# A change to a kernel

A Trainium2 kernel in raw Bass. Each change is traced through the code before it is run; then its result is given, and at the end why.

## The inputs

From the reference program:

~~~python
D_MODEL = 1024
BATCH = 1
SEQ = 512
DEPTH = 2
DEC_BATCH = 8
DEC_SEQ = 4
PAST_LEN = 4096
PAGE_SIZE = 128
D_MIX = 2 * D_MODEL
D_CONV = D_MIX // 2
D_SSD = D_MIX - D_CONV
SSD_HEAD_DIM = 64
SSD_HEADS = D_SSD // SSD_HEAD_DIM
SSD_GROUPS = 2
SSD_HEADS_PER_GROUP = SSD_HEADS // SSD_GROUPS
SSD_STATE = 128
SSD_CONV = 4
SSD_CHUNK = 128
SHORT_CONV = 3
D_XBC = D_SSD + 2 * SSD_GROUPS * SSD_STATE
D_IN_PROJ = 3 * D_CONV + D_SSD + D_XBC + SSD_HEADS
D_FF = 2816
N_EXPERTS = 8
TOP_K = 2
D_FF_EXPERT = D_FF // TOP_K
N_DENSE = (DEPTH + 1) // 2
N_MOE = DEPTH // 2
EPS = 1e-6
kernel_name = 'hymba_style_shortconv_ssd_hybrid_step'
~~~

The reference program's inputs, by name, type and shape:

~~~text
x_prompt: float32 [1, 512, 1024]
x_sample: float32 [8, 4, 1024]
c_prompt: float32 [1, 1024]
c_sample: float32 [8, 1024]
state_conva: float32 [2, 8, 2, 1024]
state_convb: float32 [2, 8, 3, 1536]
state_ssm: float32 [2, 8, 16, 64, 128]
ada_w: float32 [2, 1024, 6144]
ada_b: float32 [2, 6144]
norm_pre_mix: float32 [2, 1024]
norm_post_mix: float32 [2, 1024]
norm_pre_ffn: float32 [2, 1024]
norm_post_ffn: float32 [2, 1024]
w_in: float32 [2, 1024, 5648]
w_out: float32 [2, 2048, 1024]
conva_w: float32 [2, 3, 1024]
convb_w: float32 [2, 4, 1536]
convb_b: float32 [2, 1536]
dt_bias: float32 [2, 16]
a_log: float32 [2, 16]
d_skip: float32 [2, 16]
ssd_norm: float32 [2, 1024]
ffd_w_gate: float32 [1, 1024, 2816]
ffd_w_up: float32 [1, 1024, 2816]
ffd_w_down: float32 [1, 2816, 1024]
moe_router: float32 [1, 1024, 8]
moe_w_gate: float32 [1, 8, 1024, 1408]
moe_w_up: float32 [1, 8, 1024, 1408]
moe_w_down: float32 [1, 8, 1408, 1024]
~~~

## The kernel

This version passes the check below. Parts that the changes do not touch are left out, as marked.

~~~python
from contextlib import ExitStack
import numpy as np
import concourse.bass as bass
from concourse import mybir
ALU = mybir.AluOpType
ACT = mybir.ActivationFunctionType
F32 = mybir.dt.float32
F32R = mybir.dt.float32r
AX_X = mybir.AxisListType.X
P = 128
D = 1024
KT = D // P
SEQ = 512
NB, TS = 8, 4
NS = NB * TS
T = SEQ + NS
HALF = T // 2
DEPTH = 2
HEADS, HD, NST = 16, 64, 128
GROUPS = 2
GH = HEADS // GROUPS
GT = KT // GROUPS
CH = 128
NCH = SEQ // CH
XBC = 12
FT = 11
NE = 8
NEXP = (2, NE)
CAP = P
MAXU = (2 * T + NE * (CAP - 1)) // CAP
SLAB = KT * P
SLABMAX = FT * P
# ... lines 33 to 37 left out
SUPT = 4 * SUP
EARLY, GAP = 0, 3
def columns(*fields):
    at, out = 0, {}
# ... lines 42 to 50 left out
N_XBC, N_MIX, N_GU, N_DOWN = XBC, 4 * KT, 2 * FT, KT
EP = (N_GU + N_DOWN) // 2
# ... lines 53 to 81 stand in the diff
    def step(self, ins):
        ins.then_inc(self.sem, 1)
        self.n += 1
# ... lines 85 to 90 left out
    def leave(self, outer, times):
        base, n, each = outer
        assert self.n == each, (self.n, each)
        self.base, self.n = base, n + times * each
# ... lines 95 to 101 stand in the diff
            return where.enter_context(nc.sbuf_tensor(name, shape, dt))
        def sem(name):
            return ctx.enter_context(nc.semaphore(name))
# ... lines 105 to 107 left out
        whi = sb("whi", [P, 2, SLABMAX], F32R)
        wlo = sb("wlo", [P, 2, SLABMAX], F32R)
        with ExitStack() as conditioning:
            modT = sb("modT", [P, SUPT, 32], F32, conditioning)
        tables = sb("tables", [P, 2 * SLAB])
# ... lines 113 to 126 left out
        wreg = sb("wreg", [P, 6480])
# ... lines 128 to 138 left out
            nar_hi = sb("nar_hi", [P, KT * HEADS], F32R, narrow)
            nar_lo = sb("nar_lo", [P, KT * HEADS], F32R, narrow)
        with ExitStack() as experts:
            hid_hi = sb("hid_hi", [P, FT, T], F32R, experts)
# ... lines 143 to 149 stand in the diff
            yu = sb("yu", [P, D], F32, routed)
# ... lines 151 to 156 stand in the diff
            before_c = sb("before_c", [P, NCH + 2, NE], F32, routed)
# ... lines 158 to 168 stand in the diff
        ps = ctx.enter_context(nc.psum_tensor("ps", [P, 8, 512], F32))
        def con(name):
# ... lines 171 to 175 left out
        def view(buf, at, *shape):
            v = buf[:, at:at + int(np.prod(shape))]
            if len(shape) == 2:
                v = v.rearrange("p (a b) -> p a b", a=shape[0])
            if len(shape) == 3:
                v = v.rearrange("p (a b c) -> p a b c", a=shape[0], b=shape[1])
            return v
# ... lines 183 to 186 left out
        def over(v, n):
            return v.unsqueeze(len(v.shape)).broadcast_to([*v.shape, n])
        ident, tri, ones = con("ident"), con("tri"), con("ones").to_broadcast([P, P])
# ... lines 190 to 199 left out
        S = view(xreg, 2048, GROUPS, GH * HD)
# ... lines 201 to 240 left out
        sq = view(wreg, 0, KT, T)
        rstd = view(wreg, KT * T, T)
# ... lines 243 to 259 stand in the diff
            return ring[:, g % RING, 0:kn * ns * P].rearrange("p (k s c) -> p k s c", k=kn, s=ns)
        pr = view(tables, 1024, 5, NE)
# ... lines 262 to 265 left out
        PRIME = 2
        params_in, x_in = sem("params_in"), sem("x_in")
        raw_landed = [sem("raw_landed0"), sem("raw_landed1")]
        hi_split = sem("hi_split")
        lo_split = sem("lo_split")
        slabs_used = sem("slabs_used")
# ... lines 272 to 278 left out
        x_ready = sem("x_ready")
        act_steps, dve_steps = sem("act_steps"), sem("dve_steps")
        narhi_ready, nar_ready, nar_done, nar_taken = (sem("narhi_ready"), sem("nar_ready"), sem("nar_done"),
                                                       sem("nar_taken"))
# ... lines 283 to 300 left out
        y_out, staged, units_free = sem("y_out"), sem("staged"), sem("units_free")
# ... lines 302 to 318 stand in the diff
                                                     sem("smp_taken"))
        FIRST, USES = [], []
        pair = 0
        for L in range(DEPTH):
# ... lines 323 to 342 left out
        LAST_ORDER = (NCH, *range(NCH))
        @block.sync
        def _(sp):
# ... lines 346 to 354 left out
            for L in range(DEPTH):
                first = FIRST[L]
# ... lines 357 to 362 left out
                def expert(u, e):
                    with sp.Fori(0, FT) as j:
                        load_pair(u * EP + j + first["exp"], lambda s: w_gu0[e, j * 2 + s], SLAB)
                    with sp.Fori(0, N_DOWN // 2) as j:
                        load_pair(u * EP + j + (FT + first["exp"]), lambda s: w_dn0[e, j * 2 + s], SLABMAX)
                if L == 0:
# ... lines 369 to 402 stand in the diff
                    sp.dma_start(y_rows[n], yu[:, :]).then_inc(y_last, 16)
# ... lines 404 to 410 stand in the diff
            def ada_load(M, ks):
                for k in ks:
                    to, landed, _ = ada_slot(M, k)
                    if M != EARLY:
                        pool.wait_ge(ada_used, KT * M + k - ADA_RING + 1)
                    pool.dma_start(to.rearrange("p (n c) -> p n c", n=SUP),
                                   w_ada[SUP * M:SUP * (M + 1), k].rearrange("n p c -> p n c")).then_inc(landed, 16)
            ada_load(EARLY, range(KT))
            for L in range(DEPTH):
# ... lines 420 to 468 left out
                if L == 0:
                    pool.wait_ge(slabs_used, FIRST[0]["outB"] * 2 + PRIME)
                    ada_load(GAP, range(KT))
                pool.wait_ge(windows_out, 64 * (L + 1))
# ... lines 473 to 509 stand in the diff
            def hi(m, s, cols, where=None):
                src, landed, value = where or (raw[:, s, :], raw_landed[s], m * 16 + 16)
                act.wait_ge(landed, value)
                act.wait_ge(slabs_used, m * 2 + (s + 1))
                nc.scalar.copy(whi[:, s, 0:cols], src[:, 0:cols]).then_inc(hi_split, 1)
            def used(m, s):
                act.wait_ge(slabs_used, m * 2 + (s + 1 + PRIME))
            def load_silu():
                st.step(nc.scalar.activation(warm[:, :], con("eps"), ACT.Silu))
                st.settle()
# ... lines 520 to 550 left out
            for L in range(DEPTH):
# ... lines 552 to 673 left out
                else:
                    for c in range(NCH + 1):
                        rows = CH if c < NCH else NS
                        act.wait_ge(tok_turned, c + 1)
                        nc.scalar.copy(htok[0:rows, c, :].rearrange("p (a b) -> p a b", a=2),
                                       ps[0:rows, 2 * (c % 2):2 * (c % 2) + 2, :]).then_inc(rows_ready, 1)
                        if c == 0:
                            act.wait_ge(router_x, 1)
# ... lines 682 to 688 stand in the diff
                    def gate(u, c):
                        n = min(2, FT - 2 * c) * CAP
                        act.wait_ge(grp_used, u * NGRP + (RING + min(2 * c + 2, NGRP)))
                        act.wait_ge(made, u * NCHUNK + (c + NCHUNK - 1))
# ... lines 693 to 695 left out
                    def hid_upper(u, c):
                        n = min(2, FT - 2 * c) * CAP
                        act.wait_ge(hid_turned, u * NCHUNK + (c + 3))
                        nc.scalar.copy(hid_r_hi[:, 2 * c:2 * c + n // CAP, :].rearrange("p j t -> p (j t)"),
                                       ps[:, 6 + c % 2, 0:n]).then_inc(hidr_hi, 1)
                    def rows_upper(value):
                        act.wait_ge(xu_turned, value)
                        nc.scalar.copy(hu_hi[:, :, :].rearrange("p (a k) t -> p a (k t)", a=2), ps[:, 4:6, :]
# ... lines 704 to 722 stand in the diff
                            if g % 2 == 1 and g < 2 * NCHUNK:
                                gate(u, g // 2)
                            if g in TURN_AFTER:
# ... lines 726 to 731 stand in the diff
                    act.wait_ge(grp_used, n * NGRP + 4)
                    nc.scalar.copy(yu[:, SEQ:D], ps[:, 3, :]).then_inc(y_end, 1)
                    def square(i):
                        c = LAST_ORDER[i]
                        rows = CH if c < NCH else NS
                        act.wait_ge(y_summed, i + 1)
                        nc.scalar.activation(y_got_tile(0, c)[0:rows], y_got_tile(1, c)[0:rows], ACT.Square,
# ... lines 739 to 745 stand in the diff
                            square(i - 1)
# ... lines 747 to 752 left out
                    for i, c in enumerate(LAST_ORDER):
                        rows = CH if c < NCH else NS
# ... lines 755 to 763 left out
        def _(dve):
# ... lines 765 to 773 left out
            def link(ins):
                st.step(ins)
                st.settle()
            def coefficients(L, gain, which, one):
                m = mod[:, L, which * KT:(which + 1) * KT, :]
                if one:
                    link(v.tensor_scalar(coef[:, :, :], m, 1.0, None, ALU.add))
                    link(v.tensor_tensor(coef[:, :, :], coef[:, :, :], over(prm(L, gain), NM), ALU.mult))
                else:
                    link(v.tensor_tensor(coef[:, :, :], m, over(prm(L, gain), NM), ALU.mult))
            def by_seq(v4):
                return v4.rearrange("p k (b t) -> p k b t", b=NB)
# ... lines 786 to 831 left out
            def convolve(weights, taps, i, windows, tails, bias, before):
# ... lines 833 to 838 left out
                for j in range(taps):
# ... lines 840 to 844 left out
                    else:
                        st.settle()
                        st.step(v.scalar_tensor_tensor(acc[:, 0:SEQ], a_p, w, acc[:, 0:SEQ], ALU.mult, ALU.add))
                        last = v.scalar_tensor_tensor(seqs(acc[:, SEQ:T]), a_s, w, seqs(acc[:, SEQ:T]), ALU.mult,
# ... lines 849 to 871 left out
            for L in range(DEPTH):
# ... lines 873 to 1043 left out
                if L == 0:
                    ada_take(GAP)
# ... lines 1046 to 1051 stand in the diff
                    link(v.tensor_copy(pr[0:NS, NCH, :], ps[0:NS, 7, 32:40]))
                    link(v.tensor_reduce(pm, pr, axis=AX_X, op=ALU.max))
                    v.tensor_tensor(pr, pr, over(pm, NE), ALU.subtract).then_inc(router_x, 1)
# ... lines 1055 to 1079 left out
                    for c in range(NCH + 1):
                        link(v.tensor_tensor(before_c[:, c + 1, :], before_c[:, c, :],
# ... lines 1082 to 1087 stand in the diff
                    link(v.tensor_tensor(cmp[:, 0], before, n_units[:, :].unsqueeze(1).broadcast_to([P, NE, NE]),
# ... lines 1089 to 1095 left out
                    link(v.tensor_scalar(place[:, :, :], place[:, :, :], -1.0, None, ALU.add))
                    st.step(v.tensor_reduce(slot[:, 0, :], place[:, :, :], axis=AX_X, op=ALU.max))
# ... lines 1098 to 1104 stand in the diff
                    link(v.tensor_reduce(of_unit[:, :], is_past[:, :, :], axis=AX_X, op=ALU.add))
# ... lines 1106 to 1111 stand in the diff
                    link(v.tensor_tensor(own8[:, :, :], comb[:, :, :], own8[:, :, :], ALU.subtract))
                    st.step(v.tensor_reduce(wtok[:, 1, :], own8[:, :, :], axis=AX_X, op=ALU.add))
# ... lines 1114 to 1134 left out
                        m0, tiles = e * EP + first["exp"], e * FT
# ... lines 1136 to 1149 left out
                else:
                    def split_group(u, g):
                        dve.wait_ge(grp_rounded, u * NGRP + (g + 1))
                        v.tensor_tensor(ring_group(wlr, g).rearrange("p k s c -> p s k c"), raw_group(g),
                                        ring_group(whr, g).bitcast(F32).rearrange("p k s c -> p s k c"), ALU.subtract
                                        ).then_inc(grp_split, 1)
# ... lines 1156 to 1163 left out
                    def hid_rest(u, c):
                        n = min(2, FT - 2 * c) * CAP
                        dve.wait_ge(hidr_hi, u * NCHUNK + (c + 1))
                        v.tensor_tensor(hid_r_lo[:, 2 * c:2 * c + n // CAP, :].rearrange("p j t -> p (j t)"),
                                        ps[:, 6 + c % 2, 0:n],
                                        hid_r_hi[:, 2 * c:2 * c + n // CAP, :].rearrange("p j t -> p (j t)").bitcast(F32),
                                        ALU.subtract).then_inc(hidr_lo, 1)
                    def rows_rest(value):
                        dve.wait_ge(hu_hi_ready, value)
                        v.tensor_tensor(hu_lo[:, :, :].rearrange("p (a k) t -> p a (k t)", a=2), ps[:, 4:6, :],
                                        hu_hi[:, :, :].rearrange("p (a k) t -> p a (k t)", a=2).bitcast(F32), ALU.subtract
                                        ).then_inc(hu_lo_ready, 1)
# ... lines 1176 to 1199 stand in the diff
                    dve.wait_ge(rs_ready, 1)
                    def normed(i):
                        c = LAST_ORDER[i]
                        v.tensor_scalar(y_got_tile(1, c), y_got_tile(1, c), ssq[:, c:c + 1], None, ALU.mult
# ... lines 1204 to 1214 stand in the diff
                                               ALU.mult, ALU.add).then_inc(x_ready, 1)
        @block.tensor
# ... lines 1217 to 1233 stand in the diff
                    pe.wait_ge(ada_out, M - 1 if M % 3 == 2 else M)
                for k in ks:
                    at, landed, value = ada_slot(M, k)
                    pe.wait_ge(landed, value)
                    for r in range(SUP):
                        ins = mm(ps[32 * r:32 * r + 32, mod_bank(M), :].rearrange("p (t c) -> p t c", t=SUPT),
# ... lines 1240 to 1242 left out
            def sums_of(L, idx, src, ks, base):
                to = sums(idx)
                for n, k in enumerate(ks):
                    pe.wait_ge(sq_ready, 5 * KT * L + base + n + 1)
                    for half in range(2):
                        ins = mm(to[:, half, :], ones, src(k)[:, half * HALF:(half + 1) * HALF], start=(n == 0),
# ... lines 1249 to 1272 left out
            for L in range(DEPTH):
# ... lines 1274 to 1382 left out
                for c in range(NCH + 1):
                    rows = CH if c < NCH else NS
                    if c >= 2:
                        pe.wait_ge(rows_ready, c - 1)
                    for k in range(KT):
                        ins = nc.tensor.transpose(
                            ps[0:rows, 2 * (c % 2) + k // 4, (k % 4) * P:(k % 4 + 1) * P],
                            sq[:, k, c * CH:(c + 1) * CH] if c < NCH else smp[:, k, :], ident)
                    ins.then_inc(tok_turned, 1)
                pe.wait_ge(chosen, 1)
                rank_p = rank[:, 0:NCH, :].rearrange("p c e -> p (c e)")
                mm(ps[:, 7, 64:96], tri, rank_p, start=True, stop=True)
                mm(ps[0:NS, 7, 96:104], tri[0:NS, 0:NS], rank[0:NS, NCH, :], start=True, stop=True)
# ... lines 1396 to 1403 stand in the diff
                    ins.then_inc(xu_turned, 1)
                def bank_free(u, chunk):
                    if chunk < 2:
                        pe.wait_ge(made, u * NCHUNK + (chunk + 5))
                    elif chunk < 4:
                        pe.wait_ge(y_taken, u * 2 + (chunk - 1))
                    else:
                        pe.wait_ge(made, u * NCHUNK + (chunk - 4 + NCHUNK + 1))
                def group(u, g):
# ... lines 1413 to 1419 stand in the diff
                        a_hi, a_lo, last = hu_hi, hu_lo, KT - 1
                        if g == 0:
                            pe.wait_ge(hu_lo_ready, u + 1)
                    else:
                        a_hi, a_lo, last = hid_r_hi, hid_r_lo, FT - 1
                        pe.wait_ge(hidr_lo, u * NCHUNK + ((k0 + kn - 1) // 2 + 3))
# ... lines 1426 to 1428 left out
                    to = ps[:, chunk % 4, 0:ns * P]
                    for kk in range(kn):
                        k = k0 + kk
                        for m, (a, w) in enumerate(((a_hi, w_hi), (a_hi, w_lo), (a_lo, w_hi))):
                            ins = mm(to, a[:, k, :], w[:, kk].rearrange("p s c -> p (s c)"), start=(k + m == 0),
                                     stop=(k == last and m == 2))
                    ins.then_inc(grp_used, 1)
                def turn_hidden(u, c):
                    pe.wait_ge(made, u * NCHUNK + (NCHUNK + c + 1))
                    pe.wait_ge(hidr_lo, u * NCHUNK + (c + 1))
                    for j in range(min(2, FT - 2 * c)):
                        ins = nc.tensor.transpose(ps[:, 6 + c % 2, j * P:(j + 1) * P], hidf[:, c % 2, j * P:(j + 1) * P],
                                                  ident)
# ... lines 1442 to 1458 stand in the diff
                    return nc.tensor.transpose(to, y_got_tile(1, c)[0:rows, k * P:(k + 1) * P], ident[0:rows, 0:rows])
                pe.wait_ge(y_end, 2)
                for i, c in enumerate(LAST_ORDER):
                    pe.wait_ge(y_normed_v if i % 2 else y_normed, i // 2 + 1)
                    for k in range(KT):
                        if (i, k) == (1, KT - 1):
                            pe.wait_ge(smp_taken, 1)
                        ins = turn_y(c, k)
# ... lines 1467 to 1485 left out
    for L in range(DEPTH):
# ... lines 1487 to 1531 left out
        "w_dn1": tiles(a["moe_w_down"][0]),
# ... lines 1533 to 1552 left out
~~~

## The check

Each version is built for the chip and then run in the instruction-level simulator with its race detector on. The run must end, and the outputs must be finite and agree with the reference within bounds. A version can fail by a data race, a semaphore race, a deadlock, NaN or inf, wrong values, a read of memory that it has not written, or a refusal by the build. The simulator fills memory that was never written with NaN and refuses most reads of bytes that still belong to an earlier tile. The race detector takes semaphore waits and drains, with what follows from them, as order. Queue order serves between TensorE's matmuls and transposes, except in the row-tile case below; on another engine it does not order a compute instruction's write after an earlier compute instruction's read, whatever the distance. It also counts as data races, when nothing orders them, two engines on one PSUM bank and 32-partition quadrant, reads included; two matmuls from different row tiles of one tiling mode into one bank and quadrant; and two Pool instructions in which different Q7 cores both read or both write the same 16 partitions, the cores being counted from each operand's start partition. A wait on an engine's compute instruction covers its earlier compute instructions. Most reads of SBUF or PSUM bytes last written under another tensor's name are refused, padding included.

## Change 1, to the kernel above

~~~diff
--- before.py
+++ after.py
@@ -53,29 +53,37 @@
 LAYER_PAIRS = (N_XBC + N_MIX + 2 * KT) // 2 + NEXP[0] * EP
 RAWS, RING = 3, 4
 RAW_COLS, RING_COLS = 4 * SLAB, 4 * 4 * P
+HALF_CHUNK, D0, D1, REST = 5, 6, 7, 8
+LOADS = (0, 1, 2, 3, 4, HALF_CHUNK, REST, D0, D1)
+BUFFER = {0: 0, 1: 1, 2: 2, 3: 0, 4: 1, HALF_CHUNK: RAWS, REST: 2, D0: 0, D1: 1}
+NTH = {0: 0, 3: 1, D0: 2, 1: 0, 4: 1, D1: 2, 2: 0, REST: 1, HALF_CHUNK: 0}
+PER_UNIT = (3, 3, 2, 1)
 def group_table():
     out = []
-    for c in range(5):
+    for c in range(HALF_CHUNK):
         out += [(c, c, 0, 4, 0, 4), (c, c, 4, 4, 0, 4)]
-    out += [(5, 5, 0, 4, 0, 2), (5, 5, 4, 4, 0, 2)]
-    for c in (6, 7):
+    out += [(HALF_CHUNK, HALF_CHUNK, 0, 4, 0, 2), (HALF_CHUNK, HALF_CHUNK, 4, 4, 0, 2)]
+    for c in (D0, D1):
         out += [(c, c, 0, 3, 0, 4), (c, c, 3, 3, 0, 4), (c, c, 6, 2, 0, 4)]
-    out += [(6, 8, KT, FT - KT, 0, 4), (7, 8, KT, FT - KT, 4, 4)]
+    out += [(D0, REST, KT, FT - KT, 0, 4), (D1, REST, KT, FT - KT, 4, 4)]
     return out
 GROUPS_OF = group_table()
 NGRP = len(GROUPS_OF)
-NSLOT, NCHUNK = 9, 6
-ON_POOL = (6, 9)
+NCHUNK = 6
+ON_POOL = (10, 11)
 N_POOL = len(ON_POOL)
 N_DVE = NGRP - N_POOL
-TURN_AFTER = {4: 0, 6: 1, 8: 2, 10: 3, 12: 4, 15: 5}
-TOKENS_AFTER = 13
-assert NGRP % RING == 0 and NSLOT % RAWS == 0
+TURN_AFTER = {4: 0, 6: 1, 8: 2, 10: 3, 12: 4, 13: 5}
+TOKENS_AFTER = 14
+assert NGRP % RING == 0
 def split_count(g):
     on_pool = sum(p <= g for p in ON_POOL)
     return g + 1 - on_pool, on_pool
-def last_group(slot):
-    return max(g for g, t in enumerate(GROUPS_OF) if t[1] == slot)
+def last_group(load):
+    return max(g for g, t in enumerate(GROUPS_OF) if t[1] == load)
+def before_load(load):
+    same = [x for x in LOADS if BUFFER[x] == BUFFER[load]]
+    return same[NTH[load] - 1], NTH[load] == 0
 class Tally:
     def __init__(self, sem, engine):
         self.sem, self.engine, self.base, self.n = sem, engine, 0, 0
@@ -95,7 +103,7 @@
 def hybrid_decoder(nc, xT, cT, pack, const, count, w_router, s_conva, s_convb, s_ssm, w_ada, w_xbc, w_mix, w_out, w_gu0, w_dn0, w_gu1,
                    w_dn1, yT, o_ap, o_bp, o_sp, o_as, o_bs, o_ss):
     x_spill = nc.dram_tensor("x_spill", [P, KT * T], F32).ap()
-    h_rows = nc.dram_tensor("h_rows", [MAXU + 1, CAP, D], F32).ap()
+    h_rows = nc.dram_tensor("h_rows", [T, D], F32).ap()
     y_rows = nc.dram_tensor("y_rows", [MAXU + 1, CAP, D], F32).ap()
     with ExitStack() as ctx:
         def sb(name, shape, dt=F32, where=ctx):
@@ -143,7 +151,6 @@
             hid_lo = sb("hid_lo", [P, FT, T], F32R, experts)
             f = sb("f", [P, KT, T], F32, experts)
         with ExitStack() as routed:
-            rawr = sb("rawr", [P, RAWS, RAW_COLS], F32, routed)
             with ExitStack() as rows_out:
                 htok = sb("htok", [P, NCH + 1, D], F32, rows_out)
             xu = sb("xu", [P, D], F32, routed)
@@ -151,6 +158,10 @@
             hid_r_hi = sb("hid_r_hi", [P, FT, CAP], F32R, routed)
             hid_r_lo = sb("hid_r_lo", [P, FT, CAP], F32R, routed)
             sb("beside_htok", [P, (NCH + 1) * D - 2 * D - 2 * FT * CAP], F32, routed)
+            rawr = sb("rawr", [P, RAWS, RAW_COLS], F32, routed)
+            token_id = sb("token_id", [P, NCH + 1], F32, routed)
+            row_of = sb("row_of", [P, MAXU + 1], mybir.dt.int32, routed)
+            row_now = sb("row_now", [P, 1], mybir.dt.int32, routed)
             hu_hi = sb("hu_hi", [P, KT, CAP], F32R, routed)
             hu_lo = sb("hu_lo", [P, KT, CAP], F32R, routed)
             place = sb("place", [P, NCH + 1, NE], F32, routed)
@@ -158,11 +169,11 @@
             n_units = sb("n_units", [P, NE], F32, routed)
             end_unit = sb("end_unit", [P, NE], F32, routed)
             is_past = sb("is_past", [P, MAXU + 1, NE], F32, routed)
+            first_of = sb("first_of", [P, MAXU + 1], F32, routed)
             of_unit = sb("of_unit", [P, MAXU + 1], F32, routed)
             own8 = sb("own8", [P, NCH + 1, NE], F32, routed)
             slot = sb("slot", [P, 2, NCH + 1], F32, routed)
             wtok = sb("wtok", [P, 2, NCH + 1], F32, routed)
-            h_row = sb("h_row", [P, 2, NCH + 1], mybir.dt.int32, routed)
             y_row = sb("y_row", [P, 2, NCH + 1], mybir.dt.int32, routed)
             units = sb("units", [P, MAXU + 2], mybir.dt.int32, routed)
             ssq = sb("ssq", [P, NCH + 1], F32, routed)
@@ -243,17 +254,28 @@
         ta = view(wreg, KT * T + T, T)
         tb = view(wreg, KT * T + 2 * T, T)
         smp = view(wreg, KT * T + 3 * T, KT, NS)
-        sg = view(wreg, 0, 2, 2 * CAP)
-        hidf = view(wreg, 4 * CAP, 2, 2 * CAP)
+        sg = view(wreg, 5 * D, 2, 2 * CAP)
+        hidf = view(wreg, 5 * D + 4 * CAP, 2, 2 * CAP)
         zeros = view(tables, SUPT * 32, D)
         iota = view(tables, D + 1024 - CAP, CAP)
+        in_place = view(wreg, 0, 2 * (NCH + 1), CAP)
+        past = view(wreg, 2 * (NCH + 1) * CAP, 2 * (NCH + 1), MAXU + 1)
+        in_unit = view(wreg, 2 * (NCH + 1) * CAP + 2 * (NCH + 1) * (MAXU + 1), 2 * (NCH + 1), MAXU)
+        unit_no = view(wreg, 4 * (NCH + 1) * CAP, 2 * (NCH + 1))
+        cmp_row = view(tables, 1152, CAP)
+        raw_half = view(tables, 0, 2 * SLAB)
+        smp_out = view(tables, 0, KT, NS)
         def y_got_tile(s, c):
-            at = (s * (NCH + 1) + c) * D
-            return rawr[:, at // RAW_COLS, at % RAW_COLS:at % RAW_COLS + D]
+            if s:
+                return view(wreg, c * D, D)
+            return rawr[:, c // 4, c % 4 * D:c % 4 * D + D]
+        def raw_load(load, ns, width):
+            to = raw_half if load == HALF_CHUNK else rawr[:, BUFFER[load], :]
+            return to[:, 0:ns * width].rearrange("p (n c) -> p n c", n=ns)
         def raw_group(g):
             _, at, k0, kn, s0, ns = GROUPS_OF[g]
-            width, first_k = (SLAB, 0) if at < NSLOT - 1 else ((FT - KT) * P, KT)
-            v = rawr[:, at % RAWS, 0:(s0 + ns) * width].rearrange("p (s w) -> p s w", w=width)
+            width, first_k = ((FT - KT) * P, KT) if at == REST else (SLAB, 0)
+            v = raw_load(at, s0 + ns, width)
             return v[:, s0:s0 + ns, (k0 - first_k) * P:(k0 - first_k + kn) * P].rearrange("p s (k c) -> p s k c", c=P)
         def ring_group(ring, g):
             _, _, _, kn, _, ns = GROUPS_OF[g]
@@ -302,17 +324,19 @@
         zero_made, zero_out = sem("zero_made"), sem("zero_out")
         iota_in, chosen, counted, table_ready = sem("iota_in"), sem("chosen"), sem("counted"), sem("table_ready")
         tok_turned, tok_taken = sem("tok_turned"), sem("tok_taken")
-        rows_ready, rows_out = sem("rows_ready"), sem("rows_out")
-        slot_in = [sem("slot_in%d" % q) for q in range(RAWS)]
+        rows_ready = sem("rows_ready")
+        slot_in = [sem("slot_in%d" % q) for q in range(RAWS + 1)]
+        fetch_now, load_now = sem("fetch_now"), sem("load_now")
+        h_out, row_ready, row_made, row_copied, n_ready = (sem("h_out"), sem("row_ready"), sem("row_made"),
+                                                           sem("row_copied"), sem("n_ready"))
         grp_rounded, grp_split, grp_split_p, grp_used = (sem("grp_rounded"), sem("grp_split"), sem("grp_split_p"),
                                                          sem("grp_used"))
-        pool_seen = sem("pool_seen")
         gated, made, hid_turned = sem("gated"), sem("made"), sem("hid_turned")
         hidr_hi, hidr_lo = sem("hidr_hi"), sem("hidr_lo")
-        xu_first, xu_in, xu_turned, hu_hi_ready, hu_lo_ready = (sem("xu_first"), sem("xu_in"), sem("xu_turned"), sem("hu_hi_ready"),
+        xu_in, xu_turned, hu_hi_ready, hu_lo_ready = (sem("xu_in"), sem("xu_turned"), sem("hu_hi_ready"),
                                                       sem("hu_lo_ready"))
         y_taken, y_stored, y_end, y_last = sem("y_taken"), sem("y_stored"), sem("y_end"), sem("y_last")
-        y_got = [sem("y_got%d" % c) for c in range(NCH + 1)]
+        y_got = [[sem("y_got%d_%d" % (s, c)) for c in range(NCH + 1)] for s in range(2)]
         y_scaled, y_summed, ssq_ready, rs_ready = (sem("y_scaled"), sem("y_summed"), sem("ssq_ready"),
                                                    sem("rs_ready"))
         y_normed, y_normed_v, y_turned, smp_taken = (sem("y_normed"), sem("y_normed_v"), sem("y_turned"),
@@ -369,34 +393,43 @@
                     with sp.Fori(0, NEXP[0]) as e:
                         expert(e, e)
                 else:
+                    def load(u, e, i, first=False):
+                        from_load, of_last = before_load(i)
+                        on_dve, on_pool = split_count(last_group(from_load))
+                        if first:
+                            pass
+                        elif i == HALF_CHUNK:
+                            sp.wait_ge(grp_split_p, u * N_POOL + on_pool)
+                        else:
+                            sp.wait_ge(grp_split, u * N_DVE + (on_dve if of_last else on_dve + N_DVE))
+                            if i == D0:
+                                sp.sem_inc(load_now, 1)
+                        if i < HALF_CHUNK:
+                            src = w_gu1[e, 4 * i:4 * i + 4]
+                        elif i == HALF_CHUNK:
+                            src = w_gu1[e, 4 * i:4 * i + 2]
+                        elif i == REST:
+                            src = w_dn1[e, 0:KT, :, SLAB:SLABMAX]
+                        else:
+                            src = w_dn1[e, 4 * (i - D0):4 * (i - D0) + 4, :, 0:SLAB]
+                        sp.dma_start(raw_load(i, src.shape[0], src.shape[2]), src.rearrange("n p c -> p n c")
+                                     ).then_inc(slot_in[BUFFER[i]], 16)
+                    sp.wait_ge(x_ready, (2 * L + 1) * KT)
+                    for i in LOADS[:RAWS]:
+                        load(0, 0, i, True)
+                    for c in range(NCH + 1):
+                        rows = CH if c < NCH else NS
+                        sp.wait_ge(rows_ready, c + 1)
+                        sp.dma_start(h_rows[c * CH:c * CH + rows, :], htok[0:rows, c, :]).then_inc(h_out, 16)
+                    for i in LOADS[RAWS:]:
+                        load(0, 0, i)
                     sp.wait_ge(table_ready, 1)
-                    n = sp.value_load(units[0:1, 0:1], min_val=1, max_val=MAXU)
-                    with sp.Fori(0, n) as u:
+                    n = sp.value_load(units[0:1, 0:1], min_val=2, max_val=MAXU)
+                    with sp.Fori(1, n) as u:
                         e = sp.value_load(units[0:1, bass.ds(u + 1, 1)], min_val=0, max_val=NE - 1)
-                        for r in range(NSLOT):
-                            on_dve, on_pool = split_count(last_group((r - RAWS) % NSLOT))
-                            if r < RAWS:
-                                sp.wait_ge(grp_split, u * N_DVE + on_dve)
-                            else:
-                                if on_pool > split_count(last_group(r - RAWS - 1) if r > RAWS else -1)[1]:
-                                    sp.wait_ge(grp_split_p, u * N_POOL + on_pool)
-                                    sp.sem_inc(pool_seen, 1)
-                                sp.wait_ge(grp_split, u * N_DVE + (on_dve + N_DVE))
-                            if r < 5:
-                                src = w_gu1[e, 4 * r:4 * r + 4]
-                            elif r == 5:
-                                src = w_gu1[e, 4 * r:4 * r + 2]
-                            elif r < NSLOT - 1:
-                                src = w_dn1[e, 4 * (r - 6):4 * (r - 6) + 4, :, 0:SLAB]
-                            else:
-                                src = w_dn1[e, 0:KT, :, SLAB:SLABMAX]
-                            ns, width = src.shape[0], src.shape[2]
-                            sp.dma_start(rawr[:, r % RAWS, 0:ns * width].rearrange("p (n c) -> p n c", n=ns),
-                                         src.rearrange("n p c -> p n c")).then_inc(slot_in[r % RAWS], 16)
-                            if r == 2:
-                                sp.wait_ge(xu_turned, u + 1)
-                                sp.dma_start(xu[:, :], h_rows[u + 1]).then_inc(xu_in, 16)
-                            if r == 4:
+                        for i in LOADS:
+                            load(u, e, i)
+                            if i == 3:
                                 sp.wait_ge(y_taken, u * 2 + 2)
                                 sp.dma_start(y_rows[u], yu[:, :]).then_inc(y_stored, 16)
                     sp.wait_ge(y_end, 2)
@@ -404,7 +437,6 @@
             for k in range(0, KT, 2):
                 sp.wait_ge(x_ready, (DEPTH * 2 - 1) * KT + k + 2)
                 sp.dma_start(yT[:, k * T:(k + 2) * T], xreg[:, k * T:(k + 2) * T]).then_inc(y_out, 16)
-            sp.wait_ge(xu_in, 16)
             sp.wait_ge(y_out, 16 * (KT // 2))
         @block.gpsimd
         def _(pool):
@@ -473,37 +505,50 @@
                 if L == 0:
                     nc.gpsimd.memset(zeros, 0.0).then_inc(zero_made, 1)
                     pool.wait_ge(zero_made, 1)
-                    for rows_of in (h_rows, y_rows):
-                        pool.dma_start(rows_of.rearrange("n p d -> p n d"),
-                                       zeros.unsqueeze(1).broadcast_to([P, MAXU + 1, D])).then_inc(zero_out, 16)
                     pool.dma_start(iota, count).then_inc(iota_in, 16)
-                    pool.wait_ge(zero_out, 32)
+                    for i in range(MAXU + 1):
+                        pool.wait_ge(slabs_used, (FIRST[0]["exp"] + i) * 2 + PRIME)
+                        pool.dma_start(y_rows[i], zeros).then_inc(zero_out, 16)
+                    pool.wait_ge(zero_out, 16 * (MAXU + 1))
                     continue
-                pool.wait_ge(chosen, 2)
-                for c in range(NCH + 1):
-                    rows = CH if c < NCH else NS
-                    pool.wait_ge(rows_ready, c + 1)
-                    for s in range(2):
-                        nc.gpsimd.indirect_dma_start(
-                            h_rows.rearrange("n p d -> (n p) d"), bass.IndirectOffsetOnAxis(ap=h_row[0:rows, s, c:c + 1], axis=0),
-                            htok[0:rows, c, :], None).then_inc(rows_out, 16)
-                pool.wait_ge(rows_out, 16 * 2 * (NCH + 1))
-                pool.dma_start(xu[:, :], h_rows[0]).then_inc(xu_first, 16)
-                pool.wait_ge(table_ready, 1)
-                n = pool.value_load(units[0:1, 0:1], min_val=1, max_val=MAXU)
-                with pool.Fori(0, n) as u:
+                def fetch_rows(value, column):
+                    pool.wait_ge(xu_turned, value)
+                    nc.gpsimd.tensor_copy(row_now[:, :], column).then_inc(row_copied, 1)
+                    pool.wait_ge(row_copied, value + 1)
+                    pool.sem_inc(fetch_now, 1)
+                    nc.gpsimd.indirect_dma_start(xu[:, :], None, h_rows,
+                                                 bass.IndirectOffsetOnAxis(ap=row_now[:, 0:1], axis=0)).then_inc(xu_in, 16)
+                def split_on_pool(u):
                     for g in ON_POOL:
                         pool.wait_ge(grp_rounded, u * NGRP + (g + 1))
                         nc.gpsimd.tensor_tensor(ring_group(wlr, g).rearrange("p k s c -> p s k c"), raw_group(g),
                                                 ring_group(whr, g).bitcast(F32).rearrange("p k s c -> p s k c"),
                                                 ALU.subtract).then_inc(grp_split_p, 1)
+                def fetch_results(s, c):
+                    rows = CH if c < NCH else NS
+                    nc.gpsimd.indirect_dma_start(
+                        y_got_tile(s, c)[0:rows], None, y_rows.rearrange("n p d -> (n p) d"),
+                        bass.IndirectOffsetOnAxis(ap=y_row[0:rows, s, c:c + 1], axis=0)).then_inc(y_got[s][c], 16)
+                pool.wait_ge(h_out, 16 * (NCH + 1))
+                pool.wait_ge(row_ready, 1)
+                nc.gpsimd.tensor_copy(row_now[:, :], row_of[:, 0:1]).then_inc(row_copied, 1)
+                pool.wait_ge(row_copied, 1)
+                nc.gpsimd.indirect_dma_start(xu[:, :], None, h_rows,
+                                             bass.IndirectOffsetOnAxis(ap=row_now[:, 0:1], axis=0)).then_inc(xu_in, 16)
+                fetch_rows(1, row_of[:, 1:2])
+                pool.wait_ge(table_ready, 1)
+                n = pool.value_load(units[0:1, 0:1], min_val=2, max_val=MAXU)
+                split_on_pool(0)
+                with pool.Fori(1, n) as u:
+                    fetch_rows(u + 1, row_of[:, bass.ds(u + 1, 1)])
+                    split_on_pool(u)
+                pool.wait_ge(y_stored, n * 16 + 16)
+                pool.sem_inc(fetch_now, 1)
+                for c in LAST_ORDER:
+                    fetch_results(1, c)
                 pool.wait_ge(y_last, 16)
                 for c in LAST_ORDER:
-                    rows = CH if c < NCH else NS
-                    for s in range(2):
-                        nc.gpsimd.indirect_dma_start(
-                            y_got_tile(s, c)[0:rows], None, y_rows.rearrange("n p d -> (n p) d"),
-                            bass.IndirectOffsetOnAxis(ap=y_row[0:rows, s, c:c + 1], axis=0)).then_inc(y_got[c], 16)
+                    fetch_results(0, c)
         @block.scalar
         def _(act):
             st = Tally(act_steps, act)
@@ -682,7 +727,8 @@
                             nc.scalar.activation(pr, pr, ACT.Exp).then_inc(router_e, 1)
                     def round_group(u, g):
                         at = GROUPS_OF[g][1]
-                        act.wait_ge(slot_in[at % RAWS], u * (16 * NSLOT // RAWS) + 16 * (at // RAWS + 1))
+                        q = BUFFER[at]
+                        act.wait_ge(slot_in[q], u * (16 * PER_UNIT[q]) + 16 * (NTH[at] + 1))
                         act.wait_ge(grp_used, u * NGRP + (g + 1))
                         nc.scalar.copy(ring_group(whr, g).rearrange("p k s c -> p s k c"), raw_group(g)
                                        ).then_inc(grp_rounded, 1)
@@ -704,19 +750,7 @@
                                        ).then_inc(hu_hi_ready, 1)
                     def take_y(half):
                         nc.scalar.copy(yu[:, half * SEQ:(half + 1) * SEQ], ps[:, 2 + half, :]).then_inc(y_taken, 1)
-                    act.wait_ge(table_ready, 1)
-                    n = act.value_load(units[0:1, 0:1], min_val=1, max_val=MAXU)
-                    load_silu()
-                    rows_upper(1)
-                    with act.Fori(0, n) as u:
-                        for g in range(3):
-                            round_group(u, g)
-                        act.wait_ge(y_stored, u * 16 + 16)
-                        act.wait_ge(grp_used, u * NGRP + 3)
-                        take_y(0)
-                        round_group(u, 3)
-                        act.wait_ge(grp_used, u * NGRP + 4)
-                        take_y(1)
+                    def body(u):
                         for g in range(NGRP):
                             if g + RING < NGRP:
                                 round_group(u, g + RING)
@@ -726,6 +760,23 @@
                                 hid_upper(u, TURN_AFTER[g])
                             if g == TOKENS_AFTER + 1:
                                 rows_upper(u + 2)
+                    for g in range(RING):
+                        round_group(0, g)
+                    load_silu()
+                    rows_upper(1)
+                    body(0)
+                    act.wait_ge(table_ready, 1)
+                    n = act.value_load(units[0:1, 0:1], min_val=2, max_val=MAXU)
+                    with act.Fori(1, n) as u:
+                        for g in range(3):
+                            round_group(u, g)
+                        act.wait_ge(y_stored, u * 16 + 16)
+                        act.wait_ge(grp_used, u * NGRP + 3)
+                        take_y(0)
+                        round_group(u, 3)
+                        act.wait_ge(grp_used, u * NGRP + 4)
+                        take_y(1)
+                        body(u)
                     act.wait_ge(y_stored, n * 16 + 16)
                     act.wait_ge(grp_used, n * NGRP + 3)
                     nc.scalar.copy(yu[:, 0:SEQ], ps[:, 2, :]).then_inc(y_end, 1)
@@ -739,7 +790,7 @@
                                              accum_out=ssq[0:rows, c:c + 1]).then_inc(ssq_ready, 1)
                     for i, c in enumerate(LAST_ORDER):
                         rows = CH if c < NCH else NS
-                        act.wait_ge(y_got[c], 32)
+                        act.wait_ge(y_got[0][c], 16)
                         nc.scalar.activation(y_got_tile(0, c)[0:rows], y_got_tile(0, c)[0:rows], ACT.Copy,
                                              scale=wtok[0:rows, 0, c:c + 1]).then_inc(y_scaled, 1)
                         if i:
@@ -1046,6 +1097,12 @@
                 if L:
                     dve.wait_ge(h_ready, (2 * L + 2) * KT)
                     narrow_take(L, 1)
+                    dve.wait_ge(iota_in, 16)
+                    link(v.tensor_tensor(cmp_row, ident, iota, ALU.mult))
+                    link(v.tensor_reduce(token_id[:, 0:1], cmp_row, axis=AX_X, op=ALU.add))
+                    for c in range(1, NCH + 1):
+                        link(v.tensor_scalar(token_id[:, c:c + 1], token_id[:, 0:1], float(c * CH), None, ALU.add))
+                    link(v.tensor_scalar(first_of[:, :], iota[:, 0:MAXU + 1], float(CAP), None, ALU.mult))
                     link(v.memset(pr, 0.0))
                     dve.wait_ge(logits_done, 1)
                     st.step(v.tensor_copy(pr[:, 0:NCH, :], ps[:, 7, 0:32].rearrange("p (c e) -> p c e", c=NCH)))
@@ -1082,6 +1139,7 @@
                                              ps[:, 7, 128 + NE * c:128 + NE * (c + 1)], ALU.add))
                     total = before_c[:, NCH + 1, :]
                     link(v.tensor_scalar(n_units[:, :], total, 0.0, None, ALU.is_gt))
+                    link(v.tensor_scalar(n_units[:, 0:1], n_units[:, 0:1], 1.0, None, ALU.max))
                     for c in range(1, -(-T // CAP)):
                         link(v.tensor_scalar(end_unit[:, :], total, float(c * CAP), None, ALU.is_gt))
                         link(v.tensor_tensor(n_units[:, :], n_units[:, :], end_unit[:, :], ALU.add))
@@ -1098,7 +1156,18 @@
                     link(v.tensor_reduce(slot[:, 1, :], place[:, :, :], axis=AX_X, op=ALU.add))
                     link(v.scalar_tensor_tensor(slot[:, 1, :], slot[:, 1, :], float(NE - 2), slot[:, 0, :], ALU.add,
                                                 ALU.subtract))
-                    v.tensor_copy(h_row[:, :, :], slot[:, :, :]).then_inc(chosen, 1)
+                    ten = slot[:, :, :].rearrange("p s c -> p (s c)")
+                    link(v.tensor_tensor(past, over(ten, MAXU + 1),
+                                         first_of[:, :].unsqueeze(1).broadcast_to([P, 2 * (NCH + 1), MAXU + 1]), ALU.is_ge))
+                    st.step(v.tensor_tensor(in_unit, past[:, :, 0:MAXU], past[:, :, 1:MAXU + 1], ALU.subtract))
+                    link(v.tensor_reduce(unit_no, past[:, :, 1:MAXU + 1], axis=AX_X, op=ALU.add))
+                    for s in range(2):
+                        of_s = in_unit[:, s * (NCH + 1):(s + 1) * (NCH + 1), :]
+                        st.step(v.tensor_tensor(of_s, of_s, over(token_id[:, :], MAXU), ALU.mult))
+                    link(v.scalar_tensor_tensor(unit_no, unit_no, -float(CAP), ten, ALU.mult, ALU.add))
+                    link(v.tensor_tensor(in_place, iota.unsqueeze(1).broadcast_to([P, 2 * (NCH + 1), CAP]),
+                                         over(unit_no, CAP), ALU.is_equal))
+                    v.memset(row_of[:, :], 0).then_inc(row_made, 1)
                     link(v.tensor_tensor(end_unit[:, :], end_unit[:, :], n_units[:, :], ALU.add))
                     link(v.tensor_tensor(is_past[:, :, :], end_unit[:, :].unsqueeze(1).broadcast_to([P, MAXU + 1, NE]),
                                          over(iota[:, 0:MAXU + 1], NE), ALU.is_gt))
@@ -1106,6 +1175,8 @@
                     link(v.tensor_scalar(of_unit[:, :], of_unit[:, :], -1.0, float(NE), ALU.mult, ALU.add))
                     st.step(v.tensor_copy(units[:, 0:1], end_unit[:, NE - 1:NE]))
                     v.tensor_copy(units[:, 1:MAXU + 2], of_unit[:, :]).then_inc(table_ready, 1)
+                    dve.wait_ge(row_made, 2)
+                    v.tensor_copy(row_of[:, 0:MAXU], ps[:, 7, 256:256 + MAXU]).then_inc(row_ready, 1)
                     link(v.tensor_tensor(own8[:, :, :], place[:, :, :], over(slot[:, 0, :], NE), ALU.is_equal))
                     link(v.tensor_tensor(own8[:, :, :], own8[:, :, :], comb[:, :, :], ALU.mult))
                     link(v.tensor_reduce(wtok[:, 0, :], own8[:, :, :], axis=AX_X, op=ALU.add))
@@ -1176,24 +1247,34 @@
                     dve.sem_inc(grp_split, N_DVE)
                     dve.sem_inc(made, NCHUNK)
                     dve.sem_inc(hidr_lo, 2)
-                    dve.sem_inc(y_stored, 16)
-                    dve.wait_ge(table_ready, 1)
-                    n = dve.value_load(units[0:1, 0:1], min_val=1, max_val=MAXU)
-                    coefficients(L, "post_ffn", 5, False)
-                    rows_rest(1)
-                    with dve.Fori(0, n) as u:
-                        for g in range(-RING, NGRP):
-                            if 0 <= g + RING < NGRP and g + RING not in ON_POOL:
+                    dve.sem_inc(y_stored, 32)
+                    dve.sem_inc(y_taken, 2)
+                    dve.sem_inc(grp_split_p, N_POOL)
+                    def body(u):
+                        for g in range(NGRP):
+                            if g + RING < NGRP and g + RING not in ON_POOL:
                                 split_group(u, g + RING)
-                            if g % 2 == 1 and 0 < g < 2 * NCHUNK:
+                            if g % 2 == 1 and g < 2 * NCHUNK:
                                 make_hidden(u, g // 2)
                             if g in TURN_AFTER:
                                 hid_rest(u, TURN_AFTER[g])
                             if g == TOKENS_AFTER + 1:
                                 rows_rest(u + 2)
+                    for g in range(RING):
+                        split_group(0, g)
+                    rows_rest(1)
+                    body(0)
+                    coefficients(L, "post_ffn", 5, False)
+                    dve.wait_ge(table_ready, 1)
+                    n = dve.value_load(units[0:1, 0:1], min_val=2, max_val=MAXU)
+                    with dve.Fori(1, n) as u:
+                        for g in range(RING):
+                            split_group(u, g)
+                        body(u)
                     for i, c in enumerate(LAST_ORDER):
                         rows = CH if c < NCH else NS
                         dve.wait_ge(y_scaled, i + 1)
+                        dve.wait_ge(y_got[1][c], 16)
                         v.scalar_tensor_tensor(y_got_tile(1, c)[0:rows], y_got_tile(1, c)[0:rows],
                                                wtok[0:rows, 1, c:c + 1], y_got_tile(0, c)[0:rows], ALU.mult, ALU.add
                                                ).then_inc(y_summed, 1)
@@ -1204,11 +1285,11 @@
                                         ).then_inc(y_normed_v, 1)
                     normed(1)
                     dve.wait_ge(y_turned, 1)
-                    v.tensor_tensor(by_seq(smp), by_seq(ps[:, 0, 0:KT * NS].rearrange("p (k t) -> p k t", k=KT)),
+                    v.tensor_tensor(by_seq(smp_out), by_seq(ps[:, 0, 0:KT * NS].rearrange("p (k t) -> p k t", k=KT)),
                                     over(coef[:, :, 1:NM], TS), ALU.mult).then_inc(smp_taken, 1)
                     normed(3)
                     dve.wait_ge(smp_taken, 1)
-                    link(v.tensor_tensor(x[:, :, SEQ:T], smp, x[:, :, SEQ:T], ALU.add))
+                    link(v.tensor_tensor(x[:, :, SEQ:T], smp_out, x[:, :, SEQ:T], ALU.add))
                     for k in range(KT):
                         dve.wait_ge(y_turned, k + 2)
                         v.scalar_tensor_tensor(x[:, k, 0:SEQ], ps[:, (k + 1) % KT, :], coef[:, k, 0:1], x[:, k, 0:SEQ],
@@ -1217,17 +1298,22 @@
         def _(pe):
             mm = nc.tensor.matmul
             def slab(m, s, kt, a_hi, a_lo, tile=None):
-                pe.wait_ge(lo_split, m * 2 + (s + 1 + PRIME))
+                pe.wait_ge(hi_split, m * 2 + (s + 1))
                 pe.wait_ge(taken[s], m + 1)
                 n = 0
                 for k in range(kt):
                     if tile:
                         pe.wait_ge(tile[0], tile[1] + k + 1)
-                    for w, a in ((whi, a_hi), (whi, a_lo), (wlo, a_hi)):
+                    for a in (a_hi, a_lo):
                         for half in range(2):
-                            ins = mm(ps[:, 2 * s + half, 0:HALF], w[:, s, k * P:(k + 1) * P],
-                                     a[:, k, half * HALF:(half + 1) * HALF], start=(n < 2), stop=(n >= 6 * kt - 2))
+                            mm(ps[:, 2 * s + half, 0:HALF], whi[:, s, k * P:(k + 1) * P],
+                               a[:, k, half * HALF:(half + 1) * HALF], start=(n < 2), stop=False)
                             n += 1
+                pe.wait_ge(lo_split, m * 2 + (s + 1 + PRIME))
+                for k in range(kt):
+                    for half in range(2):
+                        ins = mm(ps[:, 2 * s + half, 0:HALF], wlo[:, s, k * P:(k + 1) * P],
+                                 a_hi[:, k, half * HALF:(half + 1) * HALF], start=False, stop=(k == kt - 1))
                 ins.then_inc(slabs_used, 1)
             def ada_pieces(M, ks):
                 if M and 0 in ks:
@@ -1396,8 +1482,15 @@
                 mm(ps[:, 7, 128:160], ones, rank_p, start=True, stop=True)
                 mm(ps[:, 7, 160:168], con("ones")[0:NS].to_broadcast([NS, P]), rank[0:NS, NCH, :], start=True, stop=True
                    ).then_inc(counted, 1)
-                def turn_rows(landed, value):
-                    pe.wait_ge(landed, value)
+                pe.wait_ge(row_made, 1)
+                for j in range(2 * (NCH + 1)):
+                    c = j % (NCH + 1)
+                    rows = CH if c < NCH else NS
+                    ins = mm(ps[:, 7, 256:256 + MAXU], in_place[0:rows, j, :], in_unit[0:rows, j, :], start=(j == 0),
+                             stop=(j == 2 * NCH + 1))
+                ins.then_inc(row_made, 1)
+                def turn_rows(value):
+                    pe.wait_ge(xu_in, value)
                     for k in range(KT):
                         ins = nc.tensor.transpose(ps[:, 4 + k // 4, (k % 4) * P:(k % 4 + 1) * P],
                                                   xu[:, k * P:(k + 1) * P], ident)
@@ -1413,7 +1506,7 @@
                     chunk, _, k0, kn, _, ns = GROUPS_OF[g]
                     on_dve, on_pool = split_count(g)
                     if g in ON_POOL:
-                        pe.wait_ge(grp_split_p, u * N_POOL + on_pool)
+                        pe.wait_ge(grp_split_p, u * N_POOL + (on_pool + N_POOL))
                     else:
                         pe.wait_ge(grp_split, u * N_DVE + (on_dve + N_DVE))
                     if chunk < NCHUNK:
@@ -1442,17 +1535,20 @@
                     ins.then_inc(hid_turned, 1)
                 pe.sem_inc(grp_used, RING)
                 pe.sem_inc(hid_turned, 2)
-                turn_rows(xu_first, 16)
-                pe.wait_ge(table_ready, 1)
-                n = pe.value_load(units[0:1, 0:1], min_val=1, max_val=MAXU)
-                with pe.Fori(0, n) as u:
+                turn_rows(16)
+                def body(u):
                     for g in range(NGRP):
                         group(u, g)
                         if g in TURN_AFTER:
                             turn_hidden(u, TURN_AFTER[g])
                         if g == TOKENS_AFTER:
                             pe.wait_ge(hu_lo_ready, u + 1)
-                            turn_rows(xu_in, u * 16 + 16)
+                            turn_rows(u * 16 + 32)
+                body(0)
+                pe.wait_ge(table_ready, 1)
+                n = pe.value_load(units[0:1, 0:1], min_val=2, max_val=MAXU)
+                with pe.Fori(1, n) as u:
+                    body(u)
                 def turn_y(c, k):
                     rows = CH if c < NCH else NS
                     to = ps[:, (k + 1) % KT, c * CH:(c + 1) * CH] if c < NCH else ps[:, 0, k * NS:(k + 1) * NS]
~~~

### Trace

1. Hunks in order.
 - Tables: named loads, `LOADS`, `BUFFER`, `NTH`, `PER_UNIT`; `ON_POOL` becomes groups 10 and 11; `TURN_AFTER` and `TOKENS_AFTER` move.
 - DRAM: `h_rows` becomes `[T, D]`.
 - SBUF: `rawr` moves behind `beside_htok`; `token_id`, `row_of`, `row_now`, `first_of` are new; `h_row` goes.
 - Views: `sg`, `hidf`, `in_place`, `past`, `in_unit`, `unit_no` in `wreg`; `cmp_row`, `raw_half`, `smp_out` in `tables`; `y_got_tile(1, c)` moves to `wreg`.
 - Semaphores: a fourth `slot_in`, `h_out`, `row_*`, `y_got` per side; `pool_seen`, `xu_first`, `rows_out` go.
 - SP: unit 0 is loaded before `table_ready`. Pool: gather instead of scatter, results fetched in two parts.
 - ACT, DVE, PE: unit 0 is peeled and loops start at 1. DVE builds the row table, PE sums it in bank 7. `slab` waits for `hi_split` first.

2. Group numbers. Chunks 0 to 4 give groups 0 to 9, the half chunk 10 and 11, D0 12 to 14, D1 15 to 17, REST 18 and 19. So NGRP = 20, N_DVE = 18. Both Pool groups read only `raw_half`, so waiting on `grp_split_p` alone for `HALF_CHUNK` covers every split of it.

3. Are raw buffers overwritten early? Unit 0, load 3: its predecessor is load 0, last group 1, wait 18 + 2 = 20; the seed is 18, so groups 0 and 1 are split. REST waits 24, D0 26, D1 28. Unit 1: load 0 follows D0, last group 14, on_dve 13, wait 18 + 13 = 31. Load 2 follows REST and waits 36, all of unit 0. A split follows its rounding, so ACT's reads are covered. Buffer 0 has 3 loads a unit; `round_group` waits 48u + 16, 32, 48. Only one load per semaphore is in flight, so its 16 counts cannot mix.

4. `raw_half` takes all 2048 columns of `tables`, including `pr`, `cmp_row` (1152 to 1279) and `iota` (1920 to 2047). Can the DMA land while DVE still needs them? Load `HALF_CHUNK` at unit 0 waits `grp_split_p` ≥ 2. Only `dve.sem_inc(grp_split_p, N_POOL)` can supply that, since Pool's split of group 10 needs the landed load. That increment stands after the `iota` uses and the `comb` use, which are inside `link`, hence settled. A sequencer increment alone would prove nothing; the settles do. Unit 1 waits 4, both splits of unit 0.

5. Does the row table read live or unwritten data? `past` starts at column 1280 (170 wide), `in_unit` at 1450 (160), `unit_no` at 2560, all over `sq`. PE's transposes of `sq` precede the matmul that increments `counted`, and `before_c` sums that matmul's output; its wait is in left-out lines. In DVE each consumer follows a `link`; the second `of_s` step is settled by the following `link`. `v.memset(row_of[:, :], 0).then_inc(row_made, 1)` lets PE start, and PE's last matmul gives row_made 2. PE's own increment cannot satisfy its wait of 1.

6. Values: slot 300 gives past 1,1,1,0..., in_unit 1 at unit 2, unit_no 2, place 44. The matmul puts the token number at partition 44, column 2. Unused places give 0, a valid row of `h_rows`. For c = NCH only 32 partitions contract. Ten matmuls accumulate in bank 7, columns 256 to 271; `start` clears bits, not data, as the Trainium skill's PSUM page states, and no other group is open there. DVE reads bank 7 after row_made 2. PE's next bank 7 write, `turn_hidden(0, 1)`, needs a DVE `made` that follows this read.

7. Pool fetches. The first gather waits `h_out` ≥ 80, so all five `htok` stores are finished before `xu`, on the same bytes, is written. Fetch 1 waits xu_turned 1 and row_copied 2. In trip u = 1: xu_turned 2, row_copied 3, column 2. Last trip, u = n − 1: column n, at most 16, zeroed by the memset. PE asks 16, then 16u + 32, finally 16(n + 1); there are n + 1 gathers. `row_now` is rewritten only after the gather that used it has been turned.

8. Result counts. `y_taken` is seeded 2 and `y_stored` 32. Body 0 needs y_taken 1 and 2. In u = 1 ACT waits y_stored 32 and grp_used 23, then 24 (4 seeded plus 19, then 20 groups), giving y_taken 3 and 4; SP waits 4 and stores unit 0 at `y_rows[1]`. At the end y_stored is 32 + 16(n − 1) = 16n + 16, as both waiters ask. n ≥ 2 holds: expert 0 is forced to one unit, and every token has another expert. The forced unit stays within 16: seven experts give at most (1088 + 889) // 128 = 15, plus 1.

9. Can `fetch_results(1, c)` read `y_rows[n]` while SP writes it? slot 1 is the smaller place, so it lies in an earlier expert than slot 0 and never in the last unit. Would a detector count the whole gathered tensor? The old code issued ten scatters into `h_rows` with no completion wait between them and passed, so whole-tensor counting is not applied. The destination is columns 0 to 5119 of `wreg`; `sg` begins at 5120 and `hidf` ends at 6143, so a running last unit is not touched.

10. Cycle test. PE group 12 needs hidr_lo 6u + 4, chunk 1, turned after group 6; group 18 needs chunk 5, turned after 13. ACT at step 13 rounds 17, which needs group 13 used, then copies chunk 5. `rows_upper` at step 15 follows PE's turn after group 14, past all `hu` reads. SP's blocking on load 3 needs only DVE splits 0 and 1. DVE's seeds come after `row_ready`, which needs PE's row matmuls, which come before PE waits on `xu_in`. No cycle.

11. Moved `rawr` starts 5120 words into the routed space, and its first loads wait x_ready 24, the end of layer 1's mixer. The small `nar_*` buffers are declared in an earlier scope; their exact bytes are in left-out lines. SBUF growth is tens of words.

12. `slab`: `hi_split` reaches 2m + s + 1 with the slab's copy, and `wlo` is read after `lo_split`. Both halves start once and stop at the last k. Could `a_lo` have relied on the earlier `lo_split` wait? The calls with `tile` show a separate readiness wait; the other callers are left out, so this stays a residual risk.

13. Tail. `smp_out` overwrites `tables` columns 0 to 255 after `y_turned`, which follows PE's use of Pool's last splits. `y_got_tile(0, c)` lands in `rawr` after `y_last`. DVE waits `y_got[1][c]`, ACT `y_got[0][c]`.

14. Forecast: no printed line gives a fault. The riskiest new access is the `HALF_CHUNK` load over `tables`, closed by `sp.wait_ge(grp_split_p, u * N_POOL + on_pool)` against DVE's late seed; next is the early slot 1 gather, closed by the order of places. The version is expected to pass, with doubt left for the hidden `slab` callers.

Verdict before the run: it passes the check (chance of passing: 72 in 100).

### Result

The version passed the check.

## Why change 1 passed

A near version failed with a data race:

~~~text
RaceCondition: Single-core race (core 0)
WRITE(nar_hi) without proper synchronization with prior op WRITE(rawr) that updates slot_in0 to 16, but this WRITE only waited on slot_in0 >= 0. The prior op is SDMA packets on HWDGE queue of SP (qSPDynamicHW) engines 0,1,2,3,4,5,6,7,8,9,10,11,12,13,14,15 (#185 on engine 0).
Prior Instruction I-339 :  SP DMACopy wait:S[x_ready]>=24 out=[dt.float32@rawr_set:[[12288, 128], [1024, 4], [1, 1024]]] in=[dt.float32@w_gu1_set:[[1024, 128], [131072, 4], [1, 1024]]] queue=qSPDynamicHW mode=Copy oob_is_err=True cce_op=AluOpType.bypass single_packet=False ant_dge_precooked=True  update:S[slot_in0]+=16
[cut]
~~~

From that version to this one:

~~~diff
--- before.py
+++ after.py
@@ -152,5 +152,4 @@
             f = sb("f", [P, KT, T], F32, experts)
         with ExitStack() as routed:
-            rawr = sb("rawr", [P, RAWS, RAW_COLS], F32, routed)
             with ExitStack() as rows_out:
                 htok = sb("htok", [P, NCH + 1, D], F32, rows_out)
@@ -160,4 +159,5 @@
             hid_r_lo = sb("hid_r_lo", [P, FT, CAP], F32R, routed)
             sb("beside_htok", [P, (NCH + 1) * D - 2 * D - 2 * FT * CAP], F32, routed)
+            rawr = sb("rawr", [P, RAWS, RAW_COLS], F32, routed)
             token_id = sb("token_id", [P, NCH + 1], F32, routed)
             row_of = sb("row_of", [P, MAXU + 1], mybir.dt.int32, routed)
~~~

The riskiest point is where `rawr` lies. SP now issues `for i in LOADS[:RAWS]` right after `sp.wait_ge(x_ready, (2 * L + 1) * KT)`, value 24. DVE still runs `narrow_take(L, 1)` for the router, after `h_ready` 32. `x_ready` 24 does not mean that the narrow scope's bytes are free: `nar_hi` is still written for the router after it.

The near version declared `rawr` first in `routed`. Its message pairs I-339, the first load (`rawr_set` offset 0, 4 blocks of 1024, wait `S[x_ready]>=24`), with a write of `nar_hi` that waited only on `slot_in0 >= 0`. That write is likely the router's; the message does not name its instruction.

This version declares `rawr` after `beside_htok`, which pads `xu`, `yu` and the two `hid_r` buffers to 1024 + 1024 + 1408 + 1408 + 256 = 5120 columns. The message shows that `nar_hi` overlaps the first 4096 columns of the old `rawr`, so it begins inside them. With 128 columns each, `nar_hi` and an adjoining `nar_lo` end below 4352, so the early loads cannot reach them.

The deciding rule, from the message and the check: DMA and engine writes to bytes that two buffers share need order between them, from semaphore waits or drains, with what follows from them. Before the change, SP's loads into `rawr` stood behind `sp.wait_ge(table_ready, 1)`, after the router.

On a chip. No chip run of this version is shown, and a pass in the simulator leaves that open.

The trace in hindsight. The forecast was right, but the deciding risk was only half closed. Step 11 found that moved `rawr` starts at column 5120 and is loaded from x_ready 24. It then left `nar_*` to left-out lines and compared no offsets; the near message supplies the missing bound.

One statement is false: step 7, "column n, at most 16, zeroed by the memset". That holds only for n = 16. For smaller n, `v.tensor_copy(row_of[:, 0:MAXU], ...)` writes column n, with zeros from the matmul. The rest recounts correctly.

Steps 5, 11 and 12 leaned on left-out lines. Step 9's reading of the detector was inferred from earlier scatters. The result settles the doubts about `slab`'s other callers and the early slot 1 gather for the simulator only.

To carry over. When a DMA load is moved earlier into a buffer that shares bytes with an earlier scope, find the last write and the last read under the old name and compare column ranges, or find a wait between each of them and the load.
